# A change to a kernel

A Trainium2 kernel in raw Bass. Each change is traced through the code before it is run; then its result is given, and at the end why.

## The inputs

From the reference program:

~~~python
D_MODEL = 1024
BATCH = 1
SEQ = 1024
DEPTH = 2
HEAD_DIM = 64
GRID_W = 64
RMS_EPS = 1e-6
NEG = -1e30
A_HEADS = 8
B_HEADS = 8
DILATED_BRANCHES = ((128, 1), (512, 4), (2048, 16))
WIN_BLOCK = 128
NA_ROWS = 8
NA_COLS = 16
C_HEADS = 16
Q_LORA = 384
KV_LORA = 128
QK_NOPE = 64
QK_ROPE = 32
V_DIM = 64
ROPE_THETA = 10000.0
Q_BLOCK = 128
T5_BUCKETS = 32
T5_MAX_DIST = 1024
T5_HEADS = max(A_HEADS, C_HEADS)
D_FF = -(-8 * D_MODEL // (3 * 256)) * 256
N_EVEN = (DEPTH + 1) // 2
N_ODD = DEPTH // 2
kernel_name = "hybrid_dilated_natten_mla_encoder"
_drawn_inputs = setup_inputs
def setup_inputs(seed: int = 0) -> dict:
    key = jax.random.key(seed)
    ks = jax.random.split(key, 20)
    f32 = jnp.float32
    def w(k, shape, fan_in):
        return jax.random.normal(k, shape, f32) * (fan_in ** -0.5)
    def gain(k, shape):
        return 1.0 + 0.01 * jax.random.normal(k, shape, f32)
    mix_a_b = (A_HEADS + B_HEADS) * HEAD_DIM
    return {
        "x": jax.random.normal(ks[0], (BATCH, SEQ, D_MODEL), f32),
        "t5_table": 0.1 * jax.random.normal(ks[1], (T5_BUCKETS, T5_HEADS), f32),
        "attn_norm": gain(ks[2], (DEPTH, D_MODEL)),
        "ffn_norm": gain(ks[3], (DEPTH, D_MODEL)),
        "even_w_in": w(ks[4], (N_EVEN, D_MODEL, 3 * mix_a_b), D_MODEL),
        "na_rpb": 0.1 * jax.random.normal(ks[5], (N_EVEN, B_HEADS, 2 * NA_ROWS - 1, 2 * NA_COLS - 1), f32),
        "even_w_out": w(ks[6], (N_EVEN, mix_a_b, D_MODEL), mix_a_b),
        "odd_w_in": w(ks[7], (N_ODD, D_MODEL, Q_LORA + KV_LORA + QK_ROPE), D_MODEL),
        "mla_q_norm": gain(ks[8], (N_ODD, Q_LORA)),
        "mla_w_uq": w(ks[9], (N_ODD, Q_LORA, C_HEADS * (QK_NOPE + QK_ROPE)), Q_LORA),
        "mla_kv_norm": gain(ks[10], (N_ODD, KV_LORA)),
        "mla_w_uk": w(ks[11], (N_ODD, KV_LORA, C_HEADS * QK_NOPE), KV_LORA),
        "mla_w_uv": w(ks[12], (N_ODD, KV_LORA, C_HEADS * V_DIM), KV_LORA),
        "odd_w_out": w(ks[13], (N_ODD, C_HEADS * V_DIM, D_MODEL), C_HEADS * V_DIM),
        "ffn_w_gate": w(ks[14], (DEPTH, D_MODEL, D_FF), D_MODEL),
        "ffn_w_up": w(ks[15], (DEPTH, D_MODEL, D_FF), D_MODEL),
        "ffn_w_down": w(ks[16], (DEPTH, D_FF, D_MODEL), D_FF),
        "final_norm": gain(ks[17], (D_MODEL,)),
    }
def setup_inputs(seed=0):
    import zlib
    import numpy as np
    out = dict(_drawn_inputs(seed))
    spreads = {}
    factors = {'t5_table': 4.676,
     'attn_norm': 8.0,
     'ffn_norm': 5.646,
     'na_rpb': 4.706,
     'mla_q_norm': 8.0,
     'mla_kv_norm': 8.0,
     'final_norm': 5.748}
    for name, (base, spread) in spreads.items():
        noise = np.random.default_rng([zlib.crc32(name.encode()), seed]).standard_normal(out[name].shape)
        drawn = base * np.exp(spread * noise) if base else spread * noise
        out[name] = __import__('jax').numpy.asarray(drawn.astype(out[name].dtype))
    for name, factor in factors.items():
        out[name] = (out[name] * factor).astype(out[name].dtype)
    return out
~~~

## The kernel

This version passes the check below. Parts that the changes do not touch are left out, as marked.

~~~python
from contextlib import ExitStack
import concourse.bass as bass
from concourse import mybir
F32 = mybir.dt.float32
F32R = mybir.dt.float32r
ALU = mybir.AluOpType
ACT = mybir.ActivationFunctionType
P = 128
SEQ = 1024
DM = 1024
KT = DM // P
HALF = SEQ // 2
QB = SEQ // P
HD = 64
DFF = 2816
NA_PAIRS = 4
NC_PAIRS = 8
A_COLS = 3 * 8 * HD
QT, KVT, ROPE = 3, 1, 32
UQ = HD + ROPE
C_SCALE = float(UQ) ** -0.5
EPS = 1e-6
GRID = 64
NROW = 14
PADW = 128
BIG = 3.0e38
TW = SEQ + SEQ - P
REL = 2 * SEQ
NSTEP = 2 * QB
PAIRS = 8
TILES = PAIRS * NSTEP
GROUPS = TILES // 2
NFF = DFF // (2 * P)
NSB = 3
TB_0 = NSB * SEQ
OFF_B = TB_0 + 2 * TW
SIN = TB_0 + 2 * TW
ONEHOT, T5E, VREL, PADT = 0, 2 * SEQ, 4 * SEQ, 6 * SEQ
RESULTS = ((1, 1), (0, 0), (0, 1), (1, 0))
B22, T1, T2, T3, T4, B11, B21 = range(7)
TIMES = (B11, T2, T1, T3, B21, B22, T4)
BLOCKS = {"gate": (4, 5, 0, 1), "up": (0, 1, 2, 3), "down": (2, 3, 4, 5)}
UNITS = 18
def b_window(i):
    if i < 2:
        return 0, 512, (6 - 2 * i) * GRID
    if i < 6:
        return 256 * (i // 2 - 1), 768, (NROW + 2 * (1 - i % 2)) * GRID
    return 512, 512, (14 - 2 * i) * GRID
def a_window(i):
    return 0, SEQ, (QB - 1 - i) * P
def times(n, d):
    return {k: n * v for k, v in d.items()}
NORM = {"sq": 8, "sqm": 7, "ms": 2, "sr": 2, "rr": 2, "nt": 16, "nh": 16, "nl": 16}
NORM_F = {"sq": 8, "sqm": 7, "ms": 2, "sr": 2, "rr": 2, "nt": 16, "tt": 16, "nh": 28, "nlp": 20, "nlv": 8}
EARLY = {"proj_0": (0, 1, 2, 3, 4, 5, 6), "proj_1": (0, 1, 2, 3, 4, 5, 6)}
LATE = {"proj_0": (7,), "proj_1": (7,)}
BACK = {"proj_0": ((0, 1, 2, 3), (4, 5, 6, 7)), "proj_1": ((0, 1, 2, 3), (4, 5, 6, 7))}
PROJ = {"st0": 4, "st1": 4, "whi": 8, "ws": 8, "sc": 8, "xa": 8,
        "xr0": 1, "xr1": 1}
FFN = {"sb0": 2, "sb1": 2, "sb2": 2, "sb3": 2, "sb4": 2, "sb5": 2, "whi": UNITS, "ws": UNITS, "sm": 8, "pu": 14,
       "post": 14, "pc": 2, "sl": 4, "pr": 4, "ah": 4, "al": 4, "dn": 16, "xa": 16}
PHASES = [
    ("load", {"tv": 2, "tc": 6}),
    ("norm_a0", {"sr": 2, "rr": 2, "nt": 16, "nh": 16, "nl": 16}),
    ("even", {"st0": 12, "st1": 12, "whi": 48, "ws": 48}),
    ("proj_0", {**PROJ, "ol0": 7, "ol1": 1, "eh": 4, "el": 4, "nh": 4, "nl": 4}),
    ("norm_f0", NORM_F),
    ("ffn_0", times(NFF, FFN)),
    ("norm_a1", {**NORM, "pk": 1}),
    ("latent", {"st0": 3, "st1": 2, "whi": 5, "ws": 5, "sc": 5, "raw": 5, "sq": 8, "sqm": 8, "sr": 4,
                "rr": 4, "nt": 8, "nh": 8, "nl": 8, "cs": 5, "rp": 4, "kr_hi": 1, "kr_lo": 1}),
    ("attn_c", {"st0": 8 * PAIRS, "whi": 2 * PAIRS, "ws": 2 * PAIRS, "sw": QT * PAIRS}),
    ("proj_1", {**PROJ, "ol0": 7, "ol1": 1, "eh": 4, "el": 4, "nh": 4, "nl": 4}),
    ("norm_f1", NORM_F),
    ("ffn_1", times(NFF, FFN)),
    ("last", {"sq": 8, "sqm": 7, "ms": 2, "sr": 2, "rr": 2, "nt": 16, "yo0": 8, "yo1": 8}),
]
PRIME = {"al": 8, "ws": 20, "sc": 20, "sqm": 2, "dn": 16, "sl": 8, "pr": 8, "xa": 16, "pu": 20, "post": 14, "pc": 4, "sm": 8}
DMAS = {"pk", "st0", "st1", "sb0", "sb1", "sb2", "sb3", "sb4", "sb5", "ol0", "ol1", "xr0", "xr1", "cs", "yo0", "yo1"}
def count_bases():
    base, now = {}, dict(PRIME)
    for phase, incs in PHASES:
        base[phase] = dict(now)
        for k, v in incs.items():
            now[k] = now.get(k, 0) + v
    return base
BASE = count_bases()
def at(phase, sem, n, it=0, per=0):
    unit = 16 if sem in DMAS else 1
    v = (BASE[phase].get(sem, 0) + n) * unit
    assert v > 0
    return v if per == 0 else it * (per * unit) + v
def filler_even(t):
    pair, x = (t - 5) // NSTEP + 1, (t - 5) % NSTEP
    if t >= 5 and pair < PAIRS and x < 12:
        return pair, x // 2, x % 2
    return None
ORDER_C = (2, 0, 3, 1, 4, 5, 6, 7)
STEPS_C = {5: 2, 6: 0, 7: 3, 8: 1, 9: 4, 11: 5, 13: 6, 15: 7}
PLAIN_C, ROTARY_C, FIRST_C = (0, 1, 4, 5), (2, 3), (2, 3, 4)
def filler_c(t):
    pair, x = t // NSTEP + 1, t % NSTEP
    if t >= 0 and pair < PAIRS and x in STEPS_C:
        return pair, STEPS_C[x]
    return None
FIRST_EVEN, KEPT_EVEN = (0, 2, 4, 1, 3, 5), (0, 2, 1, 3)
def done_even(pair, n):
    return 6 * pair + (n if pair else FIRST_EVEN.index(n)) + 1
def kept_even(pair, n):
    return 4 * pair + (n if pair else KEPT_EVEN.index(n)) + 1
def done_c(pair, n):
    return 6 * PAIRS + 8 * pair + ORDER_C.index(n) + 1
def left_c(pair, n):
    return 4 * PAIRS + 4 * pair + PLAIN_C.index(n) + 1
def kept_c(pair, n):
    return 4 * PAIRS + 6 * pair + ORDER_C.index(n) + 1
def landed_c(pair):
    return (12 * PAIRS + 12 * (pair - 1) + 8, 12 * PAIRS + 12 * (pair - 1)) if pair else (12 * PAIRS, 12 * PAIRS)
def free_c(pair, n):
    if pair == 0:
        return 16 * (12 * PAIRS + (4 if n == 5 else 0))
    return 16 * (landed_c(pair)[n not in FIRST_C]
                 + 4 * ((FIRST_C if n in FIRST_C else PLAIN_C[0:2] + (5,)).index(n)))
def flipped(ap):
    return ap.rearrange("p (b c) -> p b c", c=P)[:, :, ::-1]
def blocks(ap):
    return ap.rearrange("p (b c) -> p b c", c=P)
def build(nc, x, t5, gains, w_even, rpb, w_even_out, w_odd, w_uq, w_uk, w_uv, w_odd_out, w_gate, w_up,
          w_down, eye, flip, onehot, cos, sin, mask_b, out):
    ctx = ExitStack()
    with ctx:
        def sb(name, shape, dt):
            return ctx.enter_context(nc.sbuf_tensor(name, shape, dt))
        xT = sb("xT", [P, KT * SEQ], F32)
        row = sb("row", [P, SEQ], F32)
        rstd = sb("rstd", [P, SEQ], F32)
        eye_t = sb("eye_t", [P, P], F32)
        flip_t = sb("flip_t", [P, P], F32)
        ones = sb("ones", [P, P], F32)
        gain = sb("gain", [P, 44], F32)
        eps = sb("eps", [P, 1], F32)
        mneg = sb("mneg", [P, 4], F32)
        den = sb("den", [P, 4], F32)
        rden = sb("rden", [P, 4], F32)
        with ExitStack() as shared:
            def sh(name, shape, dt):
                return shared.enter_context(nc.sbuf_tensor(name, shape, dt))
            mid = sh("mid", [P, 4, HALF], F32)
            times_r = [sh(f"times_r{n}", [P, KT // 2, 2, HALF], F32R) for n in range(7)]
            act = sh("act", [P, 2, 2, SEQ], F32R)
            ring = sh("ring", [P, 3, 2, HALF], F32R)
            block_t = sh("block_t", [P, 6, HALF], F32)
            sums = sh("sums", [P, 2, HALF], F32)
        with ExitStack() as shared:
            sh("mid_again", [P, 4, HALF], F32)
            times_f = [sh(f"times_f{n}", [P, KT // 2, 2, HALF], F32) for n in range(7)]
        with ExitStack() as shared:
            sh("under_squares", [P, 26, SEQ], F32)
            sq_t = sh("sq_t", [P, 2, SEQ], F32)
        stage = sb("stage", [P, 2, KT * P], F32)
        hT = sb("hT", [P, 2, KT, SEQ], F32R)
        W = sb("W", [P, 2, 2, KT * P], F32R)
        with nc.sbuf_tensor("xin", [P, KT, SEQ], F32) as xin:
            pass
        kq = sb("kq", [P, 9, SEQ], F32R)
        vv = sb("vv", [P, QB, 2, P], F32R)
        pt = sb("pt", [P, 6 * SEQ], F32R)
        split_x = sb("split_x", [P, 2, HALF], F32R)
        o_lo = sb("o_lo", [HD, 256], F32)
        o_out = sb("o_out", [HD, 2, 256], F32)
        x3 = xT[:, :].rearrange("p (j t) -> p j t", j=KT)
        PT = pt[:, :].rearrange("p (s k u q) -> p s k u q", s=2, k=QB, u=3)
        cos_t = stage[:, 1, :]
        def score(t):
            return xT[:, t % NSB * SEQ:(t % NSB + 1) * SEQ]
        def table(h):
            return xT[:, TB_0 + h % 2 * TW:TB_0 + (h % 2 + 1) * TW]
        psS = [ctx.enter_context(nc.psum_tensor(f"psS{b}", [P, SEQ], F32)) for b in range(2)]
        psD_all = ctx.enter_context(nc.psum_tensor("psD", [P, 4 * HALF], F32))
# ... lines 181 to 190 left out
        def bank(part, n):
            return banks_first[n] if part == "first" else banks[part][n % 3]
# ... lines 193 to 203 left out
        S = {k: ctx.enter_context(nc.semaphore("s_" + k)) for k in names}
# ... lines 205 to 244 left out
        def _(sp):
# ... lines 246 to 318 left out
            for t in range(TILES + 6):
# ... lines 320 to 322 left out
                if t and filler_even(t - 1) and filler_even(t - 1)[2] and filler_even(t - 1)[1] < 4:
                    move_even(*filler_even(t - 1)[0:2])
                if pair < PAIRS - 1 and step in (2, 4, 10):
                    n = 3 * pair + (5 if step == 2 else 6 if step == 4 else 7)
                    if n < 3 * PAIRS:
# ... lines 328 to 336 left out
                if t == (PAIRS - 1) * NSTEP + 6:
                    sp.wait_ge(S["prod"], 6 * PAIRS)
                    early_heads("proj_0", 0, EARLY["proj_0"])
            def proj_weights(ph, w):
                sp.wait_ge(S["ws"], at(ph, "ws", 0))
                if ph == "proj_1":
                    sp.wait_ge(S["r_rot"], 2 * PAIRS)
# ... lines 344 to 347 left out
            def gate_up_blocks(ph, layer, part, it, o, free):
                w = (w_gate if part == "gate" else w_up)[layer]
                for j, f, kh in ((0, 0, 0), (1, 1, 0), (3, 1, 1), (2, 0, 1)):
# ... lines 351 to 353 left out
                    c = (it + 1 if part == "gate" or o == UNITS + 7 else it) * (2 * P) + f * P
                    src = w[kh * HALF:(kh + 1) * HALF, bass.ds(c, P)].rearrange("(k p) c -> p k c", p=P)
                    n = BLOCKS[part][j]
# ... lines 357 to 428 left out
            for t in range(TILES + 6):
# ... lines 430 to 436 left out
                if pair < PAIRS - 2 and step == 5:
                    latent_weights(pair + 2)
                if step == 9 and pair < PAIRS - 1:
                    rel_table(rel_c, TILES, 2 * pair + 2, 2 * pair + 2)
                if step == 1 and 1 <= pair < PAIRS:
                    rel_table(rel_c, TILES, 2 * pair + 1, 2 * pair + 1)
                if t == (PAIRS - 1) * NSTEP + 6:
                    sp.wait_ge(S["prod"], 14 * PAIRS)
# ... lines 445 to 456 left out
        def _(pool):
# ... lines 458 to 475 left out
                plain(pool)
                pool.tensor_copy(hi, src).then_inc(S["whi"], 1)
                pool.wait_ge(S["whi"], at(ph, "whi", n + 1, it, per))
                pool.tensor_tensor(lo, src, hi.bitcast(F32), ALU.subtract).then_inc(S["ws"], 1)
            def half_split(ph, n, half, hi, lo, b):
                c = slice(half * HALF, (half + 1) * HALF)
                pool.tensor_copy(hi[:, c], stage[:, b, c]).then_inc(S["whi"], 1)
                pool.wait_ge(S["whi"], at(ph, "whi", 2 * n + half + 1))
                pool.tensor_tensor(lo[:, c], stage[:, b, c], hi[:, c].bitcast(F32), ALU.subtract)\
                    .then_inc(S["ws"], 1)
            def even_split(n, half):
                if half == 0:
                    pool.wait_ge(S[f"st{n % 2}"], at("even", f"st{n % 2}", n // 2 + 1))
                    if n >= 3:
                        pool.wait_ge(S["prod"], max(6, 2 * (n - 1)))
                half_split("even", n, half, even_w(n // 3, n % 3, 0), even_w(n // 3, n % 3, 1), n % 2)
            def latent_split(pair, half):
                if half == 0:
                    pool.wait_ge(S["st0"], at("attn_c", "st0", 8 * (pair + 1)))
                    t = stage[:, 0, QT * P:2 * QT * P].rearrange("p (k h y s c) -> p k h y s c", k=QT, h=2, y=2, s=2)
                    for k in range(QT):
                        pool.tensor_copy(t[:, k, :, 1, :, :], t[:, k, :, 0, ::-1, :]).then_inc(S["sw"], 1)
                    pool.wait_ge(S["sw"], at("attn_c", "sw", QT * (pair + 1)))
                    if pair >= 2:
                        pool.wait_ge(S["prod"], 6 * PAIRS + 8 * (pair - 1))
                half_split("attn_c", pair, half, W[:, pair % 2, 0, :], W[:, pair % 2, 1, :], 0)
            def rotary_lo(pair, n):
                h, b = n % 2, c_buffer(pair, n)[0]
                pool.wait_ge(S["ev_hi"], kept_c(pair, n))
                pool.tensor_tensor(flipped(b[:, 1, :]), blocks(rstd[:, h * HALF:(h + 1) * HALF]),
                                   flipped(b[:, 0, :]).bitcast(F32), ALU.subtract).then_inc(S["r_lo"], 1)
            def normalise(t0, t, window):
                s = score(t)[:, 0:window(t)[1]]
                pool.wait_ge(S["recip"], t0 + t + 1)
                pool.tensor_scalar(s, s, rden[:, t % 4:t % 4 + 1], 1.0, ALU.mult, ALU.mult).then_inc(S["normed"], 1)
            def split_heads(ph, n):
                j = BACK[ph][0][n]
                pool.wait_ge(S["ol0"], at(ph, "ol0", len(EARLY[ph])))
                hi, lo = hT[:, 0, j, :], hT[:, 1, j, :]
                pool.tensor_copy(hi, lo.bitcast(F32)).then_inc(S["eh"], 1)
                pool.wait_ge(S["eh"], at(ph, "eh", n + 1))
                pool.tensor_tensor(lo, lo.bitcast(F32), hi.bitcast(F32), ALU.subtract).then_inc(S["el"], 1)
            def proj_weights(ph):
                with pool.Fori(0, 4, 1) as it:
                    for n in range(2):
                        split(ph, n, n, ("sc", n - 1, 2), it, 2)
            def split_unit(ph, it, u, src, free, first=False):
                if free:
                    pool.wait_ge(S[free[0]], at(ph, free[0], free[1], it, free[2]))
                plain(pool)
                hi, lo = unit(u, 0, first), unit(u, 1, first)
                pool.tensor_copy(hi, src).then_inc(S["whi"], 1)
                pool.wait_ge(S["whi"], at(ph, "whi", u + 1, it, UNITS))
                pool.tensor_tensor(lo, src, hi.bitcast(F32), ALU.subtract).then_inc(S["ws"], 1)
            def split_matrix(ph, part, it, o, q, counts, free):
                b = BLOCKS[part]
                for k, (src, summed, loaded) in enumerate((
                        (block_t[:, b[0], :], 0, 0), (sums[:, 1, :], 2, None), (sums[:, 0, :], 1, None),
                        (block_t[:, b[1], :], 3, None), (block_t[:, b[2], :], 0, 2), (block_t[:, b[0], :], 4, None),
                        (block_t[:, b[3], :], 0, 3))):
                    if summed:
                        pool.wait_ge(S["sm"], at(ph, "sm", 4 * q + summed, it, 8))
                    if loaded is not None:
                        n = f"sb{b[loaded]}"
                        pool.wait_ge(S[n], at(ph, n, counts[loaded // 2], it, 2))
                    split_unit(ph, it, o + k, src, free[k], o == 0)
            def split_down(ph, it, o, counts, free):
                for d in range(4):
                    n = f"sb{BLOCKS['down'][d]}"
                    pool.wait_ge(S[n], at(ph, n, counts[d // 2], it, 2))
                    split_unit(ph, it, o + d, block_t[:, BLOCKS["down"][d], :], free[d])
            def ffn_first_weights(ph):
                split_matrix(ph, "gate", 0, 0, 0, (1, 1), (None,) * 7)
            def ffn_weights(ph):
                split_matrix(ph, "up", 0, 7, 1, (2, 1), [("pu", 5 + k, 0) for k in range(7)])
                with pool.Fori(0, NFF - 1, 1) as it:
                    split_matrix(ph, "gate", it, 14, 2, (2, 3), [("pu", 12 + k, 14) for k in range(7)])
                    split_down(ph, it, 21, (2, 3), [("pu", 19, 14), ("pu", 20, 14), ("pu", 21, 14), ("dn", 4, 16)])
                    split_matrix(ph, "up", it, 25, 3, (4, 3), [("dn", 8, 16), ("dn", 12, 16), ("dn", 16, 16)]
                                 + [("pu", 22 + k, 14) for k in range(4)])
                split_down(ph, NFF - 1, 14, (2, 2), [("pu", 12, 14), ("pu", 13, 14), ("pu", 14, 14), ("dn", 4, 16)])
            def keep_times_lo(ph, k):
                for n, (i, seen, tt) in enumerate(((B11, 0, 1), (T3, 4, 2), (B22, 2, 3), (T1, 3, 3), (B21, 1, 4))):
                    pool.wait_ge(S["tt"], at(ph, "tt", 4 * k + tt))
                    pool.wait_ge(S["nh"], at(ph, "nh", 7 * k + seen + 1))
                    lo = times_f[i][:, k, 1, :]
                    pool.tensor_tensor(times_r[i][:, k, 1, :], lo, times_r[i][:, k, 0, :].bitcast(F32), ALU.subtract)\
                        .then_inc(S["nlp"], 1)
            def add_squares(ph):
                for j in range(1, KT - 1):
                    pool.wait_ge(S["sq"], at(ph, "sq", j + 1))
                    if j > 1:
                        pool.wait_ge(S["sqm"], at(ph, "sqm", j - 1))
                    pool.tensor_tensor(rstd[:, :], rstd[:, :], sq_t[:, j % 2, :], ALU.add).then_inc(S["sqm"], 1)
            for n in range(3):
                even_split(n, 0)
                even_split(n, 1)
            for t in range(TILES):
                pair, step = t // NSTEP, t % NSTEP
                normalise(0, t, window_even)
                if pair < PAIRS - 1 and step in (1, 2, 3, 4, 9, 10):
                    even_split(3 * pair + 3 + (0, 0, 1, 1, 2, 2)[(1, 2, 3, 4, 9, 10).index(step)], (step + 1) % 2)
                if pair == PAIRS - 1 and step in (8, 10, 12, 14):
                    split_heads("proj_0", (step - 8) // 2)
            proj_weights("proj_0")
            ffn_first_weights("ffn_0")
            for k in range(KT // 2):
                keep_times_lo("norm_f0", k)
            ffn_weights("ffn_0")
            add_squares("norm_a1")
            pool.wait_ge(S["pu"], at("latent", "pu", 0))
            for n in range(5):
                split("latent", n, n % 3, ("sc", n - 2, 0) if n >= 3 else None,
                      cols=KT * P if n < 4 else KT * ROPE)
            pool.wait_ge(S["sc"], at("attn_c", "sc", 0))
            for half in range(2):
                latent_split(0, half)
            for n in ROTARY_C:
                rotary_lo(0, n)
            for t in range(TILES):
                pair, step = t // NSTEP, t % NSTEP
                normalise(TILES, t, window_c)
                if filler_c(t - 1) and filler_c(t - 1)[1] in ROTARY_C:
                    rotary_lo(*filler_c(t - 1))
                if pair < PAIRS - 1 and step in (1, 3):
                    latent_split(pair + 1, step // 2)
                if pair == PAIRS - 1 and step in (8, 10, 12, 14):
                    split_heads("proj_1", (step - 8) // 2)
            proj_weights("proj_1")
            ffn_first_weights("ffn_1")
            for k in range(KT // 2):
                keep_times_lo("norm_f1", k)
            ffn_weights("ffn_1")
            add_squares("last")
        @block.tensor
        def _(pe):
            def product(ps, h, ks, wop, rhs, norm=None):
                o = ps[:, h * HALF:(h + 1) * HALF]
                for n, k in enumerate(ks):
                    if norm in BACK:
                        if k in BACK[norm][1]:
                            pe.wait_ge(S["nl"], at(norm, "nl", BACK[norm][1].index(k) + 1))
                    elif norm:
                        pe.wait_ge(S["nl"], at(norm, "nl", KT * h + k + 1))
                    pe.matmul(o, wop(0, k), rhs(0, k, h), start=n == 0, stop=False)
                    pe.matmul(o, wop(0, k), rhs(1, k, h), start=False, stop=False)
                    mm = pe.matmul(o, wop(1, k), rhs(0, k, h), start=False, stop=n == len(ks) - 1)
                return mm
            def h_of(s, k, h):
                return hT[:, s, k, h * HALF:(h + 1) * HALF]
            def mean_square(ph, tiles):
                u = 0
                for j0 in tiles:
                    for h in range(2):
                        for j in range(j0):
                            pe.wait_ge(S["sq"], at(ph, "sq", u + 1))
                            pe.matmul(psD[h][:, :], ones[:, :], row[:, (u % 2) * HALF:(u % 2 + 1) * HALF],
                                      start=j == 0, stop=j == j0 - 1).then_inc(S["sqm"], 1)
                            u += 1
                        if len(tiles) > 1 and h == 1:
                            pe.wait_ge(S["sr"], at(ph, "sr", 2 if j0 == tiles[0] else 4))
            def mean_of_rows(ph, to):
                pe.wait_ge(S["sqm"], at(ph, "sqm", KT - 1))
                for h in range(2):
                    pe.matmul(to[h], ones[:, :], rstd[:, h * HALF:(h + 1) * HALF], start=True, stop=True)\
                        .then_inc(S["ms"], 1)
            pe.wait_ge(S["toh"], 32)
# ... lines 643 to 676 left out
                        pe.wait_ge(S["p_lo"], 2 * (t0 + t - 1) + b + 1)
                    for j in range(j0, j1):
                        mm = pe.transpose(psT[b][:, (j - j0) * P:(j - j0 + 1) * P], score(t)[:, j * P:(j + 1) * P],
                                          flip_t[:, :])
                    mm.then_inc(S["turned"], 1)
            def values(t0, g, window):
                k0, nk, _ = window(2 * g)
                pe.wait_ge(S["p_lo"], 2 * t0 + 4 * g + 4)
                if g:
                    pe.wait_ge(S["o_sum"], t0 // 2 + g)
                if g % 8 == 0:
                    pe.wait_ge(S["v_lo"], (t0 + 2 * g) // 8 + 2)
                a, b = 2 * g % 3, (2 * g + 1) % 3
                units = slice(a, a + 2) if b == a + 1 else slice(a, None, -2)
                n = 0
                for j in range(nk // P):
                    for s in range(2):
                        mm = pe.matmul(blocks(ps_o[:, 0:256]), vv[:, k0 // P + j, g // 4 % 2, :],
                                       PT[:, s, j, units, :], start=n == 0, stop=n == 2 * nk // P - 1)
                        n += 1
                mm.then_inc(S["pv"], 1)
            def turn_v(t0, pair, h):
                n = t0 // 8 + 2 * pair + h
                pe.wait_ge(S["v_row"], n + 1)
                if h:
                    pe.wait_ge(S["v_lo"], n)
                elif pair:
                    pe.wait_ge(S["v_row"], n + 2)
                for j in range(4):
                    o = h * HALF + j * P
                    mm = pe.transpose(ps_p[:, j * P:(j + 1) * P], row[:, o:o + P], eye_t[:, :])
                mm.then_inc(S["v_turn"], 1)
            def even_product(pair, n, part):
                c, h = n // 2, n % 2
                if part == 0:
                    pe.wait_ge(S["ws"], at("even", "ws", 2 * (3 * pair + c) + 2))
                    if pair:
                        if n == 0:
                            pe.wait_ge(S["v_lo"], 2 * pair)
                        elif n < 5:
                            pe.wait_ge(S["ev_lo"], 4 * pair + n)
                        else:
                            pe.wait_ge(S["v_row"], 2 * pair + 1)
                    elif n < 4:
                        pe.wait_ge(S["tc"], at("load", "tc", 6))
                    else:
                        pe.wait_ge(S["sr"], at("norm_a0", "sr", 2))
                o, hi, lo = even_bank(pair, n), even_w(pair, c, 0), even_w(pair, c, 1)
                for k in range(4 * part, 4 * part + 4):
                    if pair == 0 and c == 0:
                        pe.wait_ge(S["nl"], at("norm_a0", "nl", KT * h + k + 1))
                    w = slice(k * P, (k + 1) * P)
                    pe.matmul(o, hi[:, w], h_of(0, k, h), start=k == 0, stop=False)
                    pe.matmul(o, hi[:, w], h_of(1, k, h), start=False, stop=False)
                    mm = pe.matmul(o, lo[:, w], h_of(0, k, h), start=False, stop=k == KT - 1)
                if part:
                    mm.then_inc(S["prod"], 1)
            def even_operands(h):
                q, kh, kl = even_ops(h)
                return [(q, kh), (q, kl)]
            for n in FIRST_EVEN:
                even_product(0, n, 0)
                even_product(0, n, 1)
            for t in range(-1, TILES + 3):
                pair, step = t // NSTEP, t % NSTEP
                if 2 <= t < TILES + 2:
                    turn_scores(0, t - 2, window_even)
                if t + 1 < TILES:
                    nxt = (t + 1) // NSTEP
                    if (t + 1) % NSTEP == 0:
                        pe.wait_ge(S["ev0"], 16 * 12 * (nxt + 1))
                        pe.wait_ge(S["ev1"], 16 * (12 * nxt + 8))
                    elif t == 0:
                        pe.wait_ge(S["ev_lo"], 4)
                        pe.wait_ge(S["v_row"], 2)
                    elif (t + 1) % NSTEP == 4:
                        pe.wait_ge(S["ev1"], 16 * 12 * (nxt + 1))
                    scores(0, t + 1, window_even, even_operands)
                if t >= 4 and t % 2 == 0:
                    values(0, (t - 4) // 2, window_even)
                if step in (2, 3) and 0 <= pair < PAIRS:
                    turn_v(0, pair, step - 2)
                if filler_even(t):
                    even_product(*filler_even(t))
            def proj(ph, t0):
                early, late = BACK[ph]
                pe.wait_ge(S["biased"], t0 + TILES)
                pe.wait_ge(S["el"], at(ph, "el", len(early)))
                with pe.Fori(0, 4, 1) as it:
                    for n in range(2):
                        pe.wait_ge(S["ws"], at(ph, "ws", n + 1, it, 2))
                        pe.wait_ge(S["xa"], at(ph, "xa", n - 1, it, 2))
                        for h in range(2):
                            mm = product(psS[n], h, early + late, lambda s, k, n=n: whalf(n, s, k), h_of, ph)
                        mm.then_inc(S["sc"], 1)
            def first_gate(ph, norm):
                pe.wait_ge(S["sr"], at(norm, "sr", 2))
                for k in range(KT // 2):
                    for n, b in enumerate(TIMES):
                        if k == 0:
                            pe.wait_ge(S["ws"], at(ph, "ws", n + 1))
                        if b in (T2, T4):
                            pe.wait_ge(S["nlv"], at(norm, "nlv", 2 * k + 1 + (b == T4)))
                        else:
                            pe.wait_ge(S["nlp"], at(norm, "nlp", 5 * k + 1 + (B11, T3, B22, T1, B21).index(b)))
                        mm = multiply(bank("first", n), n, True, k, b)
                        if k == KT // 2 - 1:
                            mm.then_inc(S["pu"], 1)
            def multiply(o, u, first, k, b):
                w = slice(k * P, (k + 1) * P)
                hi, lo = times_r[b][:, k, 0, :], times_r[b][:, k, 1, :]
                pe.matmul(o, unit(u, 0, first)[:, w], hi, start=k == 0, stop=False)
                pe.matmul(o, unit(u, 0, first)[:, w], lo, start=False, stop=False)
                return pe.matmul(o, unit(u, 1, first)[:, w], hi, start=False, stop=k == KT // 2 - 1)
            def matrix(ph, part, it, o, post, pc, freed):
                for n, b in enumerate(TIMES):
                    pe.wait_ge(S["ws"], at(ph, "ws", o + n + 1, it, UNITS))
                    if n in freed:
                        sem, count, per = freed[n]
                        pe.wait_ge(S[sem], at(ph, sem, count, it, per))
                    if n == 3:
                        pe.wait_ge(S["pc"], at(ph, "pc", pc, it, 2))
                    if n in (4, 5):
                        pe.wait_ge(S["post"], at(ph, "post", post + n - 3, it, 14))
                    for k in range(KT // 2):
                        mm = multiply(bank(part, n), o + n, False, k, b)
                    mm.then_inc(S["pu"], 1)
            def down(ph, it, o):
                pe.wait_ge(S["al"], at(ph, "al", 4, it, 4))
                for d in range(4):
                    pe.wait_ge(S["ws"], at(ph, "ws", o + d + 1, it, UNITS))
                    for n in range(4 * d, 4 * d + 4):
                        pe.wait_ge(S["xa"], at(ph, "xa", n - 1, it, 16))
                        c = slice(n % 2 * HALF, (n % 2 + 1) * HALF)
                        for f in range(2):
                            w = slice(f * 2 * P + n // 2 % 2 * P, f * 2 * P + (n // 2 % 2 + 1) * P)
                            hi, lo = unit(o + d, 0)[:, w], unit(o + d, 1)[:, w]
                            pe.matmul(psD[2 + n % 2], hi, act[:, f, 0, c], start=f == 0, stop=False)
                            pe.matmul(psD[2 + n % 2], hi, act[:, f, 1, c], start=False, stop=False)
                            mm = pe.matmul(psD[2 + n % 2], lo, act[:, f, 0, c], start=False, stop=f == 1)
                        mm.then_inc(S["dn"], 1)
            def ffn(ph, norm):
                first_gate(ph, norm)
                matrix(ph, "up", 0, 7, 7, 2, {0: ("pc", 1, 0), 1: ("post", 1, 0), 2: ("post", 2, 0), 6: ("pr", 1, 0)})
                with pe.Fori(0, NFF - 1, 1) as it:
                    matrix(ph, "gate", it, 14, 14, 3, {0: ("sl", 4, 4), 6: ("sl", 5, 4)})
                    down(ph, it, 21)
                    matrix(ph, "up", it, 25, 21, 4, {0: ("pr", 4, 4), 6: ("pr", 5, 4)})
                down(ph, NFF - 1, 14)
            proj("proj_0", 0)
            pe.wait_ge(S["xa"], at("norm_f0", "xa", 0))
            mean_of_rows("norm_f0", psD[3:1:-1])
            ffn("ffn_0", "norm_f0")
            pe.wait_ge(S["xa"], at("norm_a1", "xa", 0))
            mean_of_rows("norm_a1", psD[0:2])
            for h in range(2):
                for c in range(2):
                    if h == 0:
                        pe.wait_ge(S["ws"], at("latent", "ws", c + 1))
                    mm = product(psS[c], h, range(KT), lambda s, k, c=c: whalf(c, s, k), h_of,
                                 "norm_a1" if c == 0 else None)
                    if h == 1:
                        mm.then_inc(S["sc"], 1)
            for c in range(2, 5):
                pe.wait_ge(S["ws"], at("latent", "ws", c + 1))
                pe.wait_ge(S["raw"], at("latent", "raw", c - 1))
                for h in range(2):
# ... lines 844 to 847 left out
            def c_product(pair, n):
# ... lines 849 to 851 left out
                if pair:
                    if n == 2:
                        pe.wait_ge(S["v_lo"], 2 * (PAIRS + pair))
                    elif n in (0, 1):
                        pe.wait_ge(S["r_rot"], 2 * pair + n + 1)
                    elif n == 7:
                        pe.wait_ge(S["v_row"], 2 * (PAIRS + pair) + 1)
# ... lines 859 to 880 left out
            for t in range(-1, TILES + 3):
# ... lines 882 to 903 left out
                if step in (2, 3) and 0 <= pair < PAIRS:
# ... lines 905 to 914 left out
        def _(sc):
# ... lines 916 to 939 left out
            def keep_times_hi(ph):
                for k in range(KT // 2):
                    for i, sem, n in ((B11, "nt", 1), (B21, "nt", 4), (B22, "nt", 3), (T1, "tt", 1), (T3, "tt", 2),
                                      (T2, "tt", 3), (T4, "tt", 4)):
# ... lines 944 to 1015 left out
            for t in range(TILES + 5):
                pair, step = t // NSTEP, t % NSTEP
                if t and filler_even(t - 1) and filler_even(t - 1)[2]:
                    even_evict(*filler_even(t - 1)[0:2])
                if step in (3, 4) and pair < PAIRS:
# ... lines 1021 to 1046 left out
            def copy_first(ph, part, it, o, post):
# ... lines 1048 to 1050 left out
                sc.activation(m_1, bank(part, 0), ACT.Copy).then_inc(S["pc"], 1)
            def gate(ph, part, it, o, al):
                copy_first(ph, part, it, o, None if part == "first" else o - 2)
                for e, (f, h) in enumerate(RESULTS):
# ... lines 1055 to 1057 left out
                    sc.activation(gated(f, h), bank(part, 3 + e), ACT.Silu).then_inc(S["sl"], 1)
# ... lines 1059 to 1124 left out
            for t in range(TILES + 5):
# ... lines 1126 to 1128 left out
                if step in (3, 4) and pair < PAIRS:
# ... lines 1130 to 1146 left out
        def _(ve):
# ... lines 1148 to 1196 left out
            def norm_times(ph, g):
                for h in range(2):
                    reciprocal(ph, h, h)
                for k in range(KT // 2):
# ... lines 1201 to 1206 left out
                    for n, (to, a, b) in enumerate(((t1, b12, b11), (b12, b22, b12), (t2, b22, t1), (t4, b21, t2))):
                        if n == 2:
                            ve.wait_ge(S["tt"], at(ph, "tt", 4 * k + 1))
                        if n == 3:
                            ve.wait_ge(S["tt"], at(ph, "tt", 4 * k + 3))
                        ve.tensor_tensor(to, a, b, ALU.subtract).then_inc(S["tt"], 1)
# ... lines 1213 to 1274 left out
            for t in range(TILES + 5):
                pair, step = t // NSTEP, t % NSTEP
                if step in (3, 4) and pair < PAIRS:
# ... lines 1278 to 1280 left out
                if t and filler_even(t - 1) and filler_even(t - 1)[2] and filler_even(t - 1)[1] < 4:
                    even_evict(*filler_even(t - 1)[0:2])
# ... lines 1283 to 1288 left out
                if step == 10 and 3 <= pair < PAIRS - 1:
                    build_b(2 * pair + 2)
                if step == 3 and 4 <= pair < PAIRS:
# ... lines 1292 to 1309 left out
            def weight_sums(ph, part, it, q, counts, before, o, which):
                a11, a21, a12, a22 = (block_t[:, n, :] for n in BLOCKS[part])
                s1, s2 = sums[:, 0, :], sums[:, 1, :]
                for n in which:
                    for j in ((1, 3), (0,), (), (2,))[n]:
                        sem = f"sb{BLOCKS[part][j]}"
# ... lines 1316 to 1326 left out
            def combine(ph, it, part, o, pc, n):
                p = bank(part, (1, 2, 3, 3, 4, 5, 6)[n])
# ... lines 1329 to 1388 left out
            def gate(ph, part, it, o, pc):
                for n in range(7):
                    combine(ph, it, part, o, pc, n)
# ... lines 1392 to 1437 left out
            for t in range(TILES + 5):
                pair, step = t // NSTEP, t % NSTEP
                if step in (3, 4) and pair < PAIRS:
# ... lines 1441 to 1513 left out
~~~

## The check

Each version is built for the chip and then run in the instruction-level simulator with its race detector on. The run must end, and the outputs must be finite and agree with the reference within bounds. A version can fail by a data race, a semaphore race, a deadlock, NaN or inf, wrong values, a read of memory that it has not written, or a refusal by the build. The simulator fills memory that was never written with NaN and refuses most reads of bytes that still belong to an earlier tile.

## Change 1, to the kernel above

~~~diff
--- before.py
+++ after.py
@@ -556,7 +556,7 @@
                 split_down(ph, NFF - 1, 14, (2, 2), [("pu", 12, 14), ("pu", 13, 14), ("pu", 14, 14), ("dn", 4, 16)])
             def keep_times_lo(ph, k):
                 for n, (i, seen, tt) in enumerate(((B11, 0, 1), (T3, 4, 2), (B22, 2, 3), (T1, 3, 3), (B21, 1, 4))):
-                    pool.wait_ge(S["tt"], at(ph, "tt", 4 * k + tt))
+                    pass
                     pool.wait_ge(S["nh"], at(ph, "nh", 7 * k + seen + 1))
                     lo = times_f[i][:, k, 1, :]
                     pool.tensor_tensor(times_r[i][:, k, 1, :], lo, times_r[i][:, k, 0, :].bitcast(F32), ALU.subtract)\
~~~

### Trace

1. The single hunk is in `keep_times_lo(ph, k)` on the pool engine. `pool.wait_ge(S["tt"], at(ph, "tt", 4 * k + tt))` becomes `pass`, in five iterations per k, four k, two phases (`norm_f0`, `norm_f1`). The buffers concerned are `times_f[i][:, k, 1, :]` and `times_r[i][:, k, 0:2, :]`. The semaphores are `tt` (no longer waited on here), `nh` and `nlp`. No shape or index changes.

2. Aliasing comes first. `times_r` is allocated in one `shared` stack after `mid`. That stack closes, and `times_f` is allocated in the next one after `mid_again`, which has the same shape as `mid`. Both have seven tensors of `[P, KT // 2, 2, HALF]` at 4 bytes, so `times_f[i]` and `times_r[i]` cover the same bytes. The pool instruction `tensor_tensor(times_r[i][:, k, 1, :], lo, times_r[i][:, k, 0, :]...)` therefore reads the full value in slot 1 and overwrites it in place with the low part.

3. Is the pool's read still ordered behind the value's producer? The remaining wait is `nh >= 7 * k + seen + 1`. The order in `keep_times_hi` is B11, B21, B22, T1, T3, T2, T4, so `seen` of 0, 4, 2, 3, 1 for B11, T3, B22, T1, B21 matches its positions. `"nh": 28` is 7 * 4, also consistent. The scalar engine's tuples name `nt` 1, 4, 3 for the three B operands and `tt` 1, 2, 3, 4 for T1, T3, T2, T4. The scalar's bodies are left out, but these tuples are the producer counts. The high part is written after the value, and the pool reads after the high part. The read after write closes through `nh`.

4. Who else reads slot 1? The vector engine's `norm_times` runs the table `((t1, b12, b11), (b12, b22, b12), (t2, b22, t1), (t4, b21, t2))`, each subtraction incrementing `tt`. Thus b11 is last read at tt 1, b22 at tt 3, t1 at tt 3 and b21 at tt 4. The T3 value takes b12's place at tt 2. The removed counts 1, 2, 3, 3, 4 are exactly these last readers, so the deleted wait guarded the write after read. The lines that bind b11 and the others to slices are left out, yet the pool and scalar need the full value in slot 1, the operand the subtraction reads.

5. First trip, k = 0, B11. The pool now needs only nh >= base + 1. That increment comes from the scalar's first copy, which needs nt 1. It carries no knowledge of tt 1. The vector still has to form b12 and subtract b11. Nothing orders the pool's overwrite of b11 slot 1 against that vector read.

6. Does a later `nh` count order the other operands? T3 waits for nh 5, and the scalar's fifth copy needed tt 2. That covers T3 itself, whose value is written at tt 2 and not read by a later subtraction. B22 then follows in pool order with tt 2 known, but its read at tt 3 is not covered. T1 likewise is read at tt 3 and lacks cover. B21 is last, knowing tt 2 only, while its read comes at tt 4. So four of five operands are exposed.

7. Middle trip, k = 2: B11 needs nh 15, from the scalar's copy after nt 9, while its reader produces tt 9. Pool passed nh 12 for k = 1, giving at most tt 6. Last trip, k = 3: B21 needs tt 16 and the pool has at most tt 14 through nh 26. The same gap is present every time.

8. Could the engines' queues close it? Pool, vector and scalar are independent streams, and the Trainium skill's architecture overview says they synchronize only through semaphores and that unsynced access to the same memory is a real hazard. The pool's later `nlp` increment is awaited by the tensor engine and does not run back to the vector's read.

9. Other failures: removing a wait adds no cycle, so no deadlock arises. `tt` increments stay in vector order, and its remaining waits are unchanged, so no semaphore race is introduced. Operands are the same and legal. If the overwrite did land early, t1 would be computed from a low part and values would be wrong, but that depends on timing.

10. Weighing: the missing ordering exists on every schedule and is first met at k = 0, B11, in `norm_f0`, between the pool's write and the vector's read for tt 1. Wrong values are only possible. The forecast is a data race report.

Verdict before the run: it fails with a data race (chance of passing: 4 in 100).

### Result

The version failed with a data race.

~~~text
RaceCondition: Single-core race (core 0)
READ(times_f5) without proper synchronization with prior op WRITE(times_r5) which is Pool instruction #272, but this READ is only synchronized with Pool instructions through #259.
Prior Instruction I-2066 :  PL TensorTensor wait:S[s_nh]>=21 out=[dt.float32r@times_r5_set+512:[[4096, 128], [1, 512]]] in=[dt.float32@times_f5_set+512:[[4096, 128], [1, 512]], dt.float32@times_r5_set:[[4096, 128], [1, 512]]] op=AluOpType.subtract  update:S[s_nlp]++1
Current Instruction I-18465 : DVE TensorTensor wait:S[s_nt]>=20 out=[dt.float32@times_f1_set+512:[[4096, 128], [1, 512]]] in=[dt.float32@times_f3_set+512:[[4096, 128], [1, 512]], dt.float32@times_f5_set+512:[[4096, 128], [1, 512]]] op=AluOpType.subtract  update:S[s_tt]++1
~~~

## Trying a fix

Step 5 found this fault: Pool #272 waits only for s_nh>=21 (16 + 4 + 1), yet overwrites times_f5, B11, which the DVE's first subtraction still reads. Higher nh counts, reached after the scalar's likely tt waits, must cover last readers 1, 2, 3, 3, 4.

~~~diff
--- before.py
+++ after.py
@@ -556,5 +556,5 @@
                 split_down(ph, NFF - 1, 14, (2, 2), [("pu", 12, 14), ("pu", 13, 14), ("pu", 14, 14), ("dn", 4, 16)])
             def keep_times_lo(ph, k):
-                for n, (i, seen, tt) in enumerate(((B11, 0, 1), (T3, 4, 2), (B22, 2, 3), (T1, 3, 3), (B21, 1, 4))):
+                for n, (i, seen, tt) in enumerate(((B11, 3, 1), (T3, 4, 2), (B22, 5, 3), (T1, 5, 3), (B21, 6, 4))):
                     pass
                     pool.wait_ge(S["nh"], at(ph, "nh", 7 * k + seen + 1))
~~~

Waits become nh 4, 5, 6, 6, 7 per k, the copies of T1, T3, T2, T2 and T4, whose tuples name tt 1, 2, 3, 3, 4; each last read thus precedes the overwrite through the scalar. The last target is 28, the phase total. The risk is a left-out scalar wait weaker than its tuple, or one that depends on nlp, which would deadlock. Both look unlikely, since the copies read the vector's results. Chance of passing: 93 in 100.

The patched version passed the check.

The pass bears out the cause and the guess at the left-out scalar waits; no chip ran the patched version. The patch cures the fault and keeps the `tt` wait removed in both norm phases. It asks for somewhat more order than the old waits did: B11's overwrite also waits for the copies of B21, B22 and T1, B22's and T1's for that of T2, and B21's for that of T4. The `tt` fields of the tuples are now unused.

## Why change 1 failed

The deciding rule is the one the check enforces: a read by one engine and a later overwrite of the same bytes by another engine need synchronization, whichever tensor names they go by. Before the change the direct `tt` wait supplied it. A chip would be exposed too, since the Trainium skill's architecture overview says engines synchronize only through semaphores; T1 can come out wrong there if the overwrite lands before the read (not run).

The trace in hindsight. The forecast was right. Steps 4 and 5 decided it, and the message shows the predicted pair. The recount gives 7 * 2 + 0 + 1 = 15, 7 + 4 + 1 = 12 and 21 + 4 + 1 = 26, with `tt` 6 and 14 as written. Step 7 omits that `nh` 15 also follows the k = 1 copies of T2 and T4, hence `tt` 8, still below 9. Step 4 rested on left-out slice bindings; the message settles b11, b12 and t1 as `times_f5`, `times_f3` and `times_f1`, all at +512. Steps 3, 5 and 6 used the scalar tuples, whose waits are left out; the patched version rests on the same waits and passed. No run showed the exposed B22, T1 and B21 overwrites one by one.

To carry over. When a wait is removed before an overwrite, under whichever tensor name, check that the waits that remain, directly or through another engine, still order it after the last read of the old bytes by another engine, not only after the write that produced them.
